# A change to a kernel

A Trainium2 kernel in raw Bass. Each change is traced through the code before it is run; then its result is given, and at the end why.

## The inputs

From the reference program:

~~~python
D_MODEL = 1024
BATCH = 1
SEQ = 256
DEPTH = 2
N_A_LAYERS = DEPTH // 2
N_B_LAYERS = DEPTH - N_A_LAYERS
ALPHA = (2.0 * DEPTH) ** 0.25
BETA = (8.0 * DEPTH) ** -0.25
LN_EPS = 1e-5
ROPE_THETA = 10000.0
NEG = -1e30
RET_HEADS = 4
RET_DK = D_MODEL // RET_HEADS
RET_DV = 2 * RET_DK
RET_CHUNK = 128
NSA_HEADS = 16
NSA_GROUPS = 4
NSA_REP = NSA_HEADS // NSA_GROUPS
NSA_DH = D_MODEL // NSA_HEADS
KV_W = NSA_GROUPS * NSA_DH
CMP_LEN = 32
CMP_STRIDE = 16
CMP_HIDDEN = 256
SLC_BLOCK = 64
SLC_TOPK = 16
WINDOW = 512
Q_BLOCK = 128
FORCE_BONUS = 1e3
N_EXPERTS = 16
N_EXPERT_GROUPS = 4
EXPERTS_PER_GROUP = N_EXPERTS // N_EXPERT_GROUPS
TOP_K = 2
D_EXPERT = 512
DEPTH_2 = 1
A_HEADS = 4
A_QK_DIM = 64
A_V_DIM = 2 * A_QK_DIM
A_WIDTH = A_HEADS * A_V_DIM
B_PAIRS = ((128, 1), (512, 4), (2048, 16))
B_GROUPS = len(B_PAIRS)
B_HEADS = 4
B_HEAD_DIM = 128
B_WIDTH = B_HEADS * B_HEAD_DIM
B_BLOCK = 128
A_Q_COLS = A_HEADS * 2 * A_QK_DIM
A_K_COLS = A_HEADS * 2 * A_QK_DIM
def setup_inputs(seed=0):
    out = dict(first_inputs(seed))
    for name, value in second_inputs(seed + 1).items():
        if name != "x":
            out[name + "_2"] = value
    return out
def setup_inputs(seed=0):
    import zlib
    import numpy as np
    out = dict(_drawn_inputs(seed))
    spreads = {}
    factors = {'cmp_pe_k': 8.0, 'cmp_k_w1': 3.35, 'cmp_k_w2': 3.041, 'conv_b_2': 7.004}
    for name, (base, spread) in spreads.items():
        noise = np.random.default_rng([zlib.crc32(name.encode()), seed]).standard_normal(out[name].shape)
        drawn = base * np.exp(spread * noise) if base else spread * noise
        out[name] = __import__('jax').numpy.asarray(drawn.astype(out[name].dtype))
    for name, factor in factors.items():
        out[name] = (out[name] * factor).astype(out[name].dtype)
    return out
~~~

## The kernel

This version passes the check below. Parts that the changes do not touch are left out, as marked.

~~~python
from contextlib import ExitStack
import concourse.bass as bass
from concourse import mybir
F32 = mybir.dt.float32
F32R = mybir.dt.float32r
I32 = mybir.dt.int32
ALU = mybir.AluOpType
ACT = mybir.ActivationFunctionType
AX = mybir.AxisListType
P = 128
D = 1024
SEQ = 256
TT = SEQ // P
DC = D // P
DEPTH = 2
ALPHA = (2.0 * DEPTH) ** 0.25
LN_EPS = 1e-5
RMS_EPS = 1e-6
NEG = -1e30
RET_H, RET_DK, RET_DV = 4, 256, 512
NSA_H, NSA_G, NSA_DH = 16, 4, 64
NSA_REP = NSA_H // NSA_G
CMP_LEN, CMP_STRIDE, CMP_HID = 32, 16, 256
N_CMP = (SEQ - CMP_LEN) // CMP_STRIDE + 1
E, E_GROUPS, D_EXP = 16, 4, 512
E_PER = E // E_GROUPS
A_H, A_DQK, A_DV = 4, 64, 128
B_PAIRS = ((128, 1), (512, 4), (2048, 16))
B_G, B_H, B_DH = 3, 4, 128
D_FF = 2816
FFC = D_FF // P
CONV_W = 3
KC = 4
BW = 512
RING = 6
AHEAD = 2
ROUND = 12582912.0
C_ID, C_ROW, C_BEFORE, C_ONES, C_COL, C_I16, C_I4, C_END = 0, 128, 384, 512, 640, 642, 658, 662
R_DECAY, R_COS, R_SIN, R_END = 0, 1536, 1792, 2048
N_MASK, N_CMASK, N_VALID, N_COS, N_SIN, N_END = 0, 512, 542, 544, 608, 672
B_MASK, B_CAUSAL, B_INV, B_END = 0, 1152, 1408, 1504
LAM_INIT = 0.8 - 0.6
class Order:
    def __init__(self, eng, sem):
        self.eng, self.sem, self.n = eng, sem, 0
    def __call__(self, ins):
        self.n += 1
        ins.then_inc(self.sem, 1)
    def wait(self):
        self.eng.wait_ge(self.sem, self.n)
    def then(self, ins):
        self(ins)
        self.wait()
class Linear:
    def __init__(self, b0, n0, n, groups, sources, peeled):
        self.b0, self.n0, self.n, self.groups, self.sources = b0, n0, n, groups, sources
        self.peeled = peeled
        self.looped = peeled < n // 3
class State:
    def __init__(self, name, inbox):
        self.name, self.inbox = name, inbox
        self.turn = self.stage = self.hand = self.unit = self.params = 0
        self.pt_a = self.pt_v = 0
def block_program(nc, a, out):
    with ExitStack() as ctx:
        def sem(name):
            return ctx.enter_context(nc.semaphore(name))
        cursor = [16512]
        def size_of(shape):
            size = 4
            for s in shape[1:]:
                size *= s
            return (size + 31) // 32 * 32
        def keep(name, shape, dt):
            t = nc.alloc_sbuf_tensor_at(name, shape, dt, offset=cursor[0])
            cursor[0] += size_of(shape)
            return t
# ... lines 78 to 83 left out
        X = keep("X", [P, TT, D], F32)
# ... lines 85 to 97 left out
            def __init__(self, at=arena):
                self.at = at
            def __call__(self, name, shape, dt=F32, at=None):
                if at is None:
                    at = self.at
                    self.at += size_of(shape)
                assert at + size_of(shape) <= nc.sbuf_usable_end, name
                return nc.alloc_sbuf_tensor_at(name, shape, dt, offset=at)
        PS = ctx.enter_context(nc.psum_tensor("PS", [P, 8, 512], F32))
        ident = cst[:, C_ID:C_ID + P]
        before = cst[:, C_BEFORE:C_BEFORE + P]
        ones = cst[:, C_ONES:C_ONES + P]
        A = Arena()
# ... lines 111 to 118 left out
        A = Arena()
# ... lines 120 to 140 left out
        A = Arena()
# ... lines 142 to 161 left out
        def attention_buffers(A, tag, at):
            t = A("scores_" + tag, [P, 2, 3, SEQ], at=at)
            pt = A("probsT_" + tag, [P, 2, 6, P], at=at + 6144)
            return t, pt, A("tops_" + tag, [P, 2, 4], at=at + 12288), A("sums_" + tag, [P, 4, 4], at=at + 12320), \
                A("coef_" + tag, [P, 2, 4], at=at + 12384), A("rec_" + tag, [P, 2, 4], at=at + 12416)
        n_att = attention_buffers(A, "n", dup_at)
        A = Arena()
# ... lines 169 to 184 left out
        A = Arena(part_at)
# ... lines 186 to 196 left out
        A = Arena()
# ... lines 198 to 206 left out
        stage_done = sem("stage_done")
# ... lines 208 to 211 left out
        x_in, consts_in, params_in = sem("x_in"), sem("consts_in"), sem("params_in")
        turned, turned_hi, turned_lo = sem("turned"), sem("turned_hi"), sem("turned_lo")
        vector_order, scalar_order = sem("vector_order"), sem("scalar_order")
        to_scalar, to_vector, to_tensor = sem("to_scalar"), sem("to_vector"), sem("to_tensor")
# ... lines 216 to 224 left out
            def __init__(self, tag, ring):
                (self.silu_done, self.h_done, self.gathered, self.xg_hi, self.xg_lo, self.h_turned, self.h_hi,
                 self.h_lo, self.y_hi, self.y_lo, self.wg_done, self.wg_out, self.pick_ready, self.pickT_ready,
                 self.scattered) = (sem(f"{n}_{tag}") for n in moe_names)
                self.raw_ready, self.hi_done, self.lo_done, self.block_used = ring
# ... lines 230 to 235 left out
        def linear(n, groups, sources, peeled=99):
            l = Linear(blocks[0], columns[0], n, groups, sources, peeled)
            blocks[0] += n * len(groups)
            columns[0] += n
            return l
        def plain(W, first=0):
            def sources(j, turn):
                at = first + BW * j + BW * 3 * turn
                wide = min(BW, W.shape[1] - first - BW * j) if isinstance(turn, int) else BW
                return [(W[:, bass.ds(at, wide)], 0, wide)]
            return sources
        def up_sources(j, turn):
            W = a["w_up_2"][0]
            if j < 10:
                at = (j // 2) * BW + D_FF * (j % 2)
                return [(W[:, at:at + BW], 0, BW)]
            return [(W[:, 5 * BW:D_FF], 0, BW // 2), (W[:, D_FF + 5 * BW:2 * D_FF], BW // 2, BW // 2)]
# ... lines 253 to 270 left out
        def stage_end(eng, st, stages=None):
            st.stage += 1
            eng.drain().then_inc(stage_done, 1)
            eng.wait_ge(stage_done, 3 * st.stage)
        def inbox(eng, st):
            st.hand += 1
            eng.wait_ge(st.inbox, st.hand)
        def hand(eng, s):
            eng.drain().then_inc(s, 1)
        def cols_loop(eng, l, body):
            if not l.looped:
                for j in range(l.n):
                    body(j, 0)
                return
            for j in range(3 * l.peeled):
                body(j, 0)
            with eng.Fori(l.peeled, l.n // 3) as turn:
                for j in range(3):
                    body(j, turn)
        def is_first(turn):
            return isinstance(turn, int) and turn == 0
        def ready_value(b, turn):
            extra = sum(1 for t in two_piece if t % RING == b % RING and t <= b)
            return 16 * (b // RING + 1 + extra) + 16 * turn
        def load_block(sp, s, b, turn, pieces):
            slot = b % RING
            if not is_first(turn) or b >= RING:
                sp.wait_ge(s.block_used, b - RING + 1 + RING * turn)
            for src, kc, at, wide in pieces:
                sp.dma_start(raw[:, slot, 0:kc, at:at + wide],
                             src.rearrange("(c p) n -> p c n", p=P)).then_inc(s.raw_ready[slot], 16)
        def split_hi(act, s, b, turn, kc=KC, wide=BW):
            slot = b % RING
            act.wait_ge(s.raw_ready[slot], ready_value(b, turn))
            nc.scalar.activation(whi[:, slot, 0:kc, 0:wide], raw[:, slot, 0:kc, 0:wide], ACT.Copy).then_inc(s.hi_done, 1)
        def split_lo(dve, s, b, turn, kc=KC, wide=BW):
            slot = b % RING
            dve.wait_ge(s.hi_done, b + 1 + RING * turn)
            nc.vector.tensor_tensor(wlo[:, slot, 0:kc, 0:wide], raw[:, slot, 0:kc, 0:wide], whi[:, slot, 0:kc, 0:wide],
                                    ALU.subtract).then_inc(s.lo_done, 1)
        def width_of(l, j, turn):
            return max(at + wide for _, at, wide in l.sources(j, turn))
        def linear_sync(sp, l):
            def body(j, turn):
                for kb, kc in enumerate(l.groups):
                    row = sum(l.groups[:kb]) * P
                    load_block(sp, sweep_first, l.b0 + len(l.groups) * j + kb, turn,
                               [(src[row:row + kc * P, :], kc, at, wide) for src, at, wide in l.sources(j, turn)])
            cols_loop(sp, l, body)
        def linear_tensor(pe, l, xh, xl, channels=False):
            nk = len(l.groups)
            def body(j, turn):
                p = j % 3
                if not is_first(turn) or j >= 3:
                    pe.wait_ge(acc_free, 2 * (l.n0 + j - 2) + 6 * turn)
                wide = width_of(l, j, turn)
                for kb, kc in enumerate(l.groups):
                    b = l.b0 + nk * j + kb
                    pe.wait_ge(lo_done, b + 1 + RING * turn)
                    c0, q = sum(l.groups[:kb]), b % RING
                    if channels:
                        for m in range(4):
                            for c in range(kc):
                                for i, (w, x) in enumerate(((whi, xh), (wlo, xh), (whi, xl))):
                                    last = nc.tensor.matmul(
                                        PS[:, 2 * p + m // 2, (m % 2) * SEQ:(m % 2 + 1) * SEQ],
                                        w[:, q, c, m * P:(m + 1) * P], x[:, c0 + c, :],
                                        start=(kb == 0 and c == 0 and i == 0 and m % 2 == 0),
                                        stop=(kb == nk - 1 and c == kc - 1 and i == 2), skip_group_check=True)
                    else:
                        for tt in range(TT):
                            for c in range(kc):
                                for i, (x, w) in enumerate(((xh, whi), (xh, wlo), (xl, whi))):
                                    last = nc.tensor.matmul(
                                        PS[:, 2 * p + tt, 0:wide], x[:, c0 + c, tt * P:(tt + 1) * P],
                                        w[:, q, c, 0:wide], start=(kb == 0 and c == 0 and i == 0),
                                        stop=(kb == nk - 1 and c == kc - 1 and i == 2))
                    last.then_inc(block_used, 1)
            cols_loop(pe, l, body)
        def linear_side(eng, l, split, evacuate=None, ahead=True):
            nk = len(l.groups)
            def take(j, turn):
                if evacuate is not None:
                    eng.wait_ge(block_used, l.b0 + nk * (j + 1) + RING * turn)
                    evacuate(j, turn)
            def body(j, turn):
                for kb, kc in enumerate(l.groups):
                    if nk * j + kb >= AHEAD or not is_first(turn):
                        split(eng, sweep_first, l.b0 + nk * j + kb, turn, kc, width_of(l, j, turn))
                if j > 0 or not is_first(turn):
                    take(j - 1, turn)
            cols_loop(eng, l, body)
            if ahead:
                for b in range(AHEAD):
                    split(eng, sweep_first, l.b0 + nk * l.n + b, 0)
            take(l.n - 1, 0)
        def scalar_evacuate(dst, func=ACT.Copy, scale=1.0):
            def evacuate(j, turn):
                for tt in range(TT):
                    o = dst[:, j + 3 * turn, tt, :] if is_first(turn) else dst[:, bass.ds(3 * turn + j, 1), tt, :]
                    src = PS[:, 2 * (j % 3) + tt, :]
                    if not is_first(turn):
                        src = src.unsqueeze(1)
                    nc.scalar.activation(o, src, func, scale=scale).then_inc(acc_free, 1)
            return evacuate
        def turn_tensor(pe, st, source, chunks):
            for c in range(0, chunks, 2):
                if c >= 16:
                    pe.wait_ge(turned_lo, st.turn - 7)
                st.turn += 1
                for i in range(2):
                    for tt in range(TT):
                        last = nc.tensor.transpose(
                            PS[:, (c // 2) % 8, i * SEQ + tt * P:i * SEQ + (tt + 1) * P], source(tt, c + i), ident)
                last.then_inc(turned, 1)
        def turn_scalar(act, st, hi, chunks):
            for c in range(0, chunks, 2):
                st.turn += 1
                act.wait_ge(turned, st.turn)
                nc.scalar.activation(hi[:, c:c + 2, :].rearrange("p c t -> p (c t)"), PS[:, (c // 2) % 8, :],
                                     ACT.Copy).then_inc(turned_hi, 1)
        def turn_vector(dve, st, hi, lo, chunks):
            for c in range(0, chunks, 2):
                st.turn += 1
                dve.wait_ge(turned_hi, st.turn)
                if lo is None:
                    nc.vector.drain().then_inc(turned_lo, 1)
                else:
                    nc.vector.tensor_tensor(lo[:, c:c + 2, :].rearrange("p c t -> p (c t)"), PS[:, (c // 2) % 8, :],
                                            hi[:, c:c + 2, :].rearrange("p c t -> p (c t)"),
                                            ALU.subtract).then_inc(turned_lo, 1)
        def root_scalar(act, st, cols):
            inbox(act, st)
            nc.scalar.activation(small[:, cols], small[:, cols], ACT.Sqrt).then_inc(to_vector, 1)
        def root_vector(dve, st, o, cols):
            hand(dve, to_scalar)
            inbox(dve, st)
            o.then(nc.vector.reciprocal(small[:, cols], small[:, cols]))
# ... lines 409 to 443 left out
        def ret_pairs():
            return [(0, 0), (0, 1), (1, 1)]
# ... lines 446 to 469 left out
        def retention_scalar(act, st):
            for h in range(RET_H):
                root_scalar(act, st, slice(8, 10))
                if h == 0:
                    nc.scalar.activation(ret_proj[:, 8:12, :, :], ret_proj[:, 8:12, :, :],
                                         ACT.Silu).then_inc(ret_gates, 1)
        def retention_vector(dve, st, o):
            def decay(h):
                dve.wait_ge(ret_scores, h + 1)
                if h >= 2:
                    dve.wait_ge(ret_pv, h - 1)
                nc.vector.tensor_tensor(ret_sd[:, h % 2].rearrange("p a b -> p (a b)"), PS[:, h % 2, 0:3 * P],
                                        ret_c[:, R_DECAY + 3 * P * h:R_DECAY + 3 * P * (h + 1)],
                                        ALU.mult).then_inc(ret_decayed, 1)
            def gated(h):
                dve.wait_ge(ret_gates, 1)
                dve.wait_ge(ret_out, 2 * (h + 1))
                for qt in range(TT):
                    o(nc.vector.tensor_tensor(ret_o[:, qt, h, :], ret_o[:, qt, h, :], ret_proj[:, 8 + h, qt, :],
                                              ALU.mult))
# ... lines 490 to 512 left out
        def residual_evacuate(o, factor):
            def evacuate(j, turn):
                for tt in range(TT):
                    x = X[:, tt, j * BW:(j + 1) * BW]
                    nc.vector.scalar_tensor_tensor(x, x, factor, PS[:, 2 * (j % 3) + tt, :], ALU.mult,
                                                   ALU.add).then_inc(acc_free, 1)
            return evacuate
# ... lines 520 to 545 left out
        def router_scalar(act, st):
            inbox(act, st)
            nc.scalar.activation(slot_of[0:E, 0, :], PS[0:E, 4, 0:SEQ], ACT.Sigmoid).then_inc(to_tensor, 1)
            inbox(act, st)
            nc.scalar.activation(affinity.rearrange("p t e -> p (t e)"), PS[:, 0, 0:TT * E],
                                 ACT.Copy).then_inc(to_vector, 1)
        def router_vector(dve, st, o):
            def wide(v, *shape):
                for _ in range(len(shape) - len(v.shape)):
                    v = v.unsqueeze(len(v.shape))
                return v.broadcast_to(list(shape))
# ... lines 557 to 617 left out
        def expert_blocks(layer, e):
            gate, up, down = (a[n][layer] for n in ("moe_w_gate", "moe_w_up", "moe_w_down"))
            def of(W):
                return W[e] if isinstance(e, int) else W[bass.ds(e, 1)].rearrange("a k n -> (a k) n")
            g, u, d = of(gate), of(up), of(down)
            half = KC * P
            return [g[0:half], g[half:], u[0:half], u[half:], d[:, BW:], d[:, 0:BW]]
        def experts_loop(eng, body):
            body(0, True, False)
            with eng.Fori(1, E - 1) as e:
                body(e, False, False)
            body(E - 1, False, True)
        def sweep_sync(sp, s, layer, b0):
            def body(e, first, last):
                for i, src in enumerate(expert_blocks(layer, e)):
                    if isinstance(e, int):
                        load_block(sp, s, b0 + RING * e + i, 0, [(src, KC, 0, BW)])
                    else:
                        load_block(sp, s, b0 + i, e, [(src, KC, 0, BW)])
            experts_loop(sp, body)
        def at_block(b0, i, e):
            return (b0 + i + RING * e, 0) if isinstance(e, int) else (b0 + i, e)
        def sweep_tensor(pe, s, b0, v0, second):
            def gather(v, half):
                for c in range(4 * half, 4 * half + 4):
                    for i, (x, tt) in enumerate(((xn_h, 0), (xn_l, 0), (xn_h, 1), (xn_l, 1))):
                        last = nc.tensor.matmul(PS[:, 6 + half, (c % 4) * P:(c % 4 + 1) * P],
                                                x[:, tt, c * P:(c + 1) * P], pick[:, tt, :],
                                                start=(i == 0), stop=(i == 3))
                last.then_inc(s.gathered, 1)
            def product(bank, b, turn, x0, xh, xl, start, stop):
                pe.wait_ge(s.lo_done, b + 1 + RING * turn)
                q = b % RING
                for c in range(KC):
                    for i, (x, w) in enumerate(((xh, whi), (xh, wlo), (xl, whi))):
                        last = nc.tensor.matmul(PS[:, bank, :], x[:, x0 + c, :], w[:, q, c, :],
                                                start=(start and c == 0 and i == 0),
                                                stop=(stop and c == KC - 1 and i == 2))
                last.then_inc(s.block_used, 1)
# ... lines 657 to 706 left out
            def xg(n, half):
                act.wait_ge(s.gathered, n)
                nc.scalar.activation(xg_h[:, 4 * half:4 * half + 4, :].rearrange("p c j -> p (c j)"),
                                     PS[:, 6 + half, :], ACT.Copy).then_inc(s.xg_hi, 1)
            def y(v, half, b, turn):
                act.wait_ge(s.block_used, b + 1 + RING * turn)
                nc.scalar.activation(y_h[:, half, :], PS[:, 5 - half, :], ACT.Identity,
                                     scale=w_slot[:, 0:1]).then_inc(s.y_hi, 1)
# ... lines 715 to 748 left out
            def xg(n, half):
                dve.wait_ge(s.xg_hi, n)
                nc.vector.tensor_tensor(xg_l[:, 4 * half:4 * half + 4, :].rearrange("p c j -> p (c j)"),
                                        PS[:, 6 + half, :],
                                        xg_h[:, 4 * half:4 * half + 4, :].rearrange("p c j -> p (c j)"),
                                        ALU.subtract).then_inc(s.xg_lo, 1)
            def y(n, half):
                dve.wait_ge(s.y_hi, n)
                nc.vector.scalar_tensor_tensor(y_l[:, half, :], PS[:, 5 - half, :], w_slot[:, 0:1], y_h[:, half, :],
                                               ALU.mult, ALU.subtract).then_inc(s.y_lo, 1)
            def selection(e):
                for tt in range(TT):
                    mine = slot_no[:, tt, e:e + 1] if isinstance(e, int) else slot_no[:, tt, bass.ds(e, 1)]
                    last = nc.vector.tensor_scalar(pick[:, tt, :], slots, mine, None, ALU.is_equal)
                last.then_inc(s.pick_ready, 1)
# ... lines 764 to 804 left out
            def __init__(self, tt, segs, masks, joint, scale, values, extra=None, finish=None):
                self.tt, self.segs, self.masks, self.joint, self.scale = tt, segs, masks, joint, scale
                self.values, self.extra, self.finish = values, extra, finish
                self.w = P * (tt + 1)
                self.blocks = len(segs) * (tt + 1)
                self.apart = len({q.start_partition() if callable(q.start_partition) else q.start_partition
                                  for q, _ in segs}) > 1
            def scores_at(self, i, k):
                bank, at = (k, 0) if self.apart else (k // 2, (k % 2) * SEQ)
                return PS[:, 2 * (i % 2) + bank, at:at + self.w]
# ... lines 815 to 933 left out
            def finish(i):
                dve.wait_ge(att_pv, u0 + i + 1)
                u = units[i]
                u.finish(o, u, PS[:, 6 + i % 2, :], sums[:, i % 4], rec[:, i % 2], coef[:, i % 2]).then_inc(att_out, 1)
# ... lines 938 to 956 left out
        def nsa_rotate(dve, o, x, heads):
            for tt in range(TT):
                cos, sin = (n_c[:, at + 32 * tt:at + 32 * tt + 32] for at in (N_COS, N_SIN))
                rope_vector(dve, o, x[:, tt, 0:heads * NSA_DH].rearrange("p (h b d) -> p h b d", h=heads, b=2),
                            cos, sin, heads, 32)
        def nsa_gates_vector(dve, o):
            for tt in range(TT):
                g = n_g48[:, tt, :].rearrange("p (h k) -> p k h", k=3)
                o(nc.vector.tensor_copy(n_gate[:, tt, 0, :], g[:, 1, :]))
                o(nc.vector.tensor_copy(n_gate[:, tt, 1, :], g[:, 2, :]))
                o(nc.vector.tensor_scalar(n_gate[:, tt, 2, :], g[:, 0, :], n_c[:, N_VALID + tt:N_VALID + tt + 1], None,
                                          ALU.mult))
        def nsa_double(i, copy):
            k, at = ((0, 0), (0, 256), (1, 0), (2, 0))[i]
            for tt in range(TT):
                src = n_kv[:, k, tt, at:at + 256].rearrange("p (g d) -> p g d", g=NSA_G)
                for b in range(2):
                    copy(n_dup[:, tt, i, :, b * NSA_DH:(b + 1) * NSA_DH], src)
# ... lines 975 to 1003 left out
        def compress_scalar(act, st):
            for k in range(2):
                inbox(act, st)
                nc.scalar.activation(cmp_g[0:60, k, :], PS[0:60, 1 + 3 * k, 0:CMP_HID],
                                     ACT.Gelu_apprx_tanh).then_inc(to_tensor, 1)
# ... lines 1009 to 1053 left out
        def square_scalar(act, st, src, scratch):
            for tt in range(TT):
                nc.scalar.activation(scratch[:, tt], src[:, tt], ACT.Square, accum_out=small[:, 8 + tt:9 + tt])
            hand(act, to_vector)
            root_scalar(act, st, slice(8, 10))
        def rms_vector(dve, st, o, n):
            inbox(dve, st)
            o(nc.vector.tensor_scalar(small[:, 8:10], small[:, 8:10], 1.0 / n, RMS_EPS, ALU.mult, ALU.add))
            root_vector(dve, st, o, slice(8, 10))
        def scaled_rows(dve, o, dst, src, gain):
            o.wait()
            for tt in range(TT):
                o(nc.vector.scalar_tensor_tensor(dst[:, tt, :], src[:, tt, :], small[:, 8 + tt:9 + tt],
                                                 gb[:, gain, :], ALU.mult, ALU.mult))
            o.wait()
# ... lines 1069 to 1098 left out
            def wrap():
                o.then(nc.vector.tensor_scalar(m, r, two_pi / 2, None, ALU.is_gt))
                o.then(nc.vector.scalar_tensor_tensor(r, m, -two_pi, r, ALU.mult, ALU.add))
                o.then(nc.vector.tensor_scalar(m, r, -two_pi / 2, None, ALU.is_lt))
                o.then(nc.vector.scalar_tensor_tensor(r, m, two_pi, r, ALU.mult, ALU.add))
# ... lines 1104 to 1109 left out
            def finish(o, u, bank, sums, rec, coef):
                o.then(nc.vector.reciprocal(rec[:, 0:2], sums[:, 0:2]))
                o.then(nc.vector.tensor_tensor(coef[:, 1:2], rec[:, 1:2], small[:, 40:41], ALU.mult))
                dst = a_o[:, u.tt, u.head, :]
                o.then(nc.vector.tensor_scalar(dst, bank[:, 0:P], rec[:, 0:1], None, ALU.mult))
                return nc.vector.scalar_tensor_tensor(dst, bank[:, P:2 * P], coef[:, 1:2], dst, ALU.mult, ALU.add)
# ... lines 1116 to 1127 left out
            def finish(o, u, bank, sums, rec, coef):
                o.then(nc.vector.reciprocal(rec[:, 0:1], sums[:, 0:1]))
                return nc.vector.tensor_scalar(b_o[:, u.tt, u.head, :], bank[:, 0:P], rec[:, 0:1], None, ALU.mult)
# ... lines 1131 to 1140 left out
                    u.head = h
                    units.append(u)
            return units
        def conv_coef(j, m):
            if j < 10:
                return 4 * (j // 2) + m + FFC * (j % 2)
            return 20 + m if m < 2 else FFC + 20 + m - 2
        def ff_place(j, m):
            return (j % 2, m) if j < 10 else (m // 2, m % 2)
        def ff_scalar(act, st):
            def evacuate(j, turn):
                if j % 2 == 0 and j > 0:
                    act.wait_ge(ff_product, j // 2)
                for m in range(4):
                    k, c = ff_place(j, m)
                    n = conv_coef(j, m)
                    last = nc.scalar.activation(
                        ff_u[:, k, c, :], PS[:, 2 * (j % 3) + m // 2, (m % 2) * SEQ:(m % 2 + 1) * SEQ], ACT.Identity,
                        scale=conv_c[:, 2, n:n + 1], bias=conv_c[:, 3, n:n + 1])
                    if m % 2:
                        last.then_inc(conv_first, 1)
                if j % 2 or j == 10:
                    pair, n = j // 2, 4 if j < 10 else 2
                    act.wait_ge(conv_done, 2 * (j + 1))
                    nc.scalar.activation(ff_u[:, 0, 0:n, :], ff_u[:, 0, 0:n, :],
                                         ACT.Gelu_apprx_tanh).then_inc(ff_gelu, 1)
                    act.wait_ge(ff_product, pair + 1)
                    nc.scalar.activation(ffT_h[:, 4 * pair:4 * pair + n, :], ff_a[:, 0:n, :],
                                         ACT.Copy).then_inc(ff_hi, 1)
            return evacuate
        def ff_vector(dve, st, o):
            def evacuate(j, turn):
                for half in range(2):
                    dve.wait_ge(conv_first, 2 * j + half + 1)
                    for tap in (1, 0):
                        for m in (2 * half, 2 * half + 1):
                            k, c = ff_place(j, m)
                            n = conv_coef(j, m)
                            late = 2 - tap
                            src = PS[:, 2 * (j % 3) + half, (m % 2) * SEQ:(m % 2 + 1) * SEQ]
                            dst = ff_u[:, k, c, late:SEQ]
                            last = nc.vector.scalar_tensor_tensor(dst, src[:, 0:SEQ - late], conv_c[:, tap, n:n + 1],
                                                                  dst, ALU.mult, ALU.add)
                            o(last)
                        o.wait()
                    nc.vector.drain().then_inc(conv_done, 1)
                    nc.vector.drain().then_inc(acc_free, 1)
                if j % 2 or j == 10:
                    pair, n = j // 2, 4 if j < 10 else 2
                    dve.wait_ge(ff_gelu, pair + 1)
                    if pair:
                        dve.wait_ge(ff_hi, pair)
                        o.wait()
                    nc.vector.tensor_tensor(ff_a[:, 0:n, :], ff_u[:, 0, 0:n, :], ff_u[:, 1, 0:n, :],
                                            ALU.mult).then_inc(ff_product, 1)
                    dve.wait_ge(ff_hi, pair + 1)
                    o(nc.vector.tensor_tensor(ffT_l[:, 4 * pair:4 * pair + n, :], ff_a[:, 0:n, :],
                                              ffT_h[:, 4 * pair:4 * pair + n, :], ALU.subtract))
            return evacuate
        def params(eng, st, loads):
            for dst, src in loads:
                st.params += 1
                if st.name == "scalar":
                    eng.dma_start(dst, src, allow_slow_non_contiguous=dst.dtype == I32).then_inc(params_in, 16)
        def row(v):
            return v.unsqueeze(0).broadcast_to([P, v.shape[0]])
        def norm_params(g, b=None):
            return [(gb[:, 0, :], row(g))] + ([(gb[:, 1, :], row(b))] if b is not None else [])
        def nsa_params():
            w2k = a["cmp_k_w2"].rearrange("(c p) d -> p c d", p=P)
            return [(cmp_w1[0][:, :, :], a["cmp_k_w1"].rearrange("(c p) n -> p c n", p=P))] + [
                (cmp_w2k[:, :, 0, :], w2k), (cmp_w2k[:, :, 1, :], w2k),
                (cmp_w2v[:, :, :], a["cmp_v_w2"].rearrange("(c p) d -> p c d", p=P))] + [
                (cmp_pe[0:CMP_LEN // 2, k, :], a[n].rearrange("(s b) d -> s (b d)", b=2))
                for k, n in enumerate(("cmp_pe_k", "cmp_pe_v"))]
        def a_params():
            return [(b_c[:, :], a["c_block"]), (pos_i[:, :], a["positions_2"].rearrange("a (t p) -> p (a t)", p=P)),
                    (lam_in[:, :, :].rearrange("p a d -> p (a d)"), row(a["diff_lambda_2"].rearrange("l a d -> (l a d)"))),
                    (head_g[:, :], row(a["diff_head_g_2"][0]))]
        def conv_params():
            return [(conv_in[0:2 * FFC, i, :], a["conv_w_2"][0, i].rearrange("(c p) -> c p", p=P))
                    for i in range(CONV_W)] + [
                (conv_in[0:2 * FFC, CONV_W, :], a["conv_b_2"][0].rearrange("(c p) -> c p", p=P))]
        def moe_layer_tensor(pe, st, layer):
            turn_tensor(pe, st, lambda tt, c: X[:, tt, c * P:(c + 1) * P], DC)
            pe.wait_ge(turned_lo, st.turn)
            router_tensor(pe, st)
            stage_end(pe, st)
            stage_end(pe, st)
            sweep_tensor(pe, sweep_first, moe_b0[layer], E * layer, 0)
            stage_end(pe, st)
            crowded = pe.value_load(flag_i[0:1, 0:1], min_val=0, max_val=1)
            with pe.If(crowded > 0):
                sweep_tensor(pe, sweep_second[layer], 0, 0, 1)
            stage_end(pe, st)
            stage_end(pe, st)
        def moe_layer_scalar(act, st, layer):
            params(act, st, norm_params(a["ln_ffn_g"][layer], a["ln_ffn_b"][layer]))
            turn_scalar(act, st, th, DC)
            nc.scalar.activation(xn_h[:, :, :], X[:, :, :], ACT.Copy).then_inc(to_vector, 1)
            router_scalar(act, st)
            stage_end(act, st)
            for i in range(4):
                nc.scalar.activation(slot_of[:, 2 * i:2 * i + 2, :].rearrange("p e t -> p (e t)"), PS[:, i, :], ACT.Copy)
            stage_end(act, st)
            sweep_scalar(act, sweep_first, moe_b0[layer], E * layer, 0)
            stage_end(act, st)
            crowded = act.value_load(flag_i[0:1, 0:1], min_val=0, max_val=1)
            with act.If(crowded > 0):
                sweep_scalar(act, sweep_second[layer], 0, 0, 1)
            stage_end(act, st)
            for b in range(AHEAD):
                split_hi(act, sweep_first, moe_b0[layer] + RING * E + b, 0)
            root_scalar(act, st, slice(8, 10))
            stage_end(act, st)
        def moe_layer_vector(dve, st, o, layer):
            params(dve, st, norm_params(a["ln_ffn_g"][layer], a["ln_ffn_b"][layer]))
            turn_vector(dve, st, th, tl, DC)
            inbox(dve, st)
            o(nc.vector.tensor_tensor(xn_l[:, :, :], X[:, :, :], xn_h[:, :, :], ALU.subtract))
            o(nc.vector.memset(zero_r[:, :].bitcast(F32), 0.0))
            router_vector(dve, st, o)
            stage_end(dve, st)
            for i in range(4, 8):
                o(nc.vector.tensor_copy(slot_of[:, 2 * i:2 * i + 2, :].rearrange("p e t -> p (e t)"), PS[:, i, :]))
            stage_end(dve, st)
            sweep_vector(dve, sweep_first, moe_b0[layer], E * layer, 0)
            stage_end(dve, st)
            crowded = dve.value_load(flag_i[0:1, 0:1], min_val=0, max_val=1)
            with dve.If(crowded > 0):
                sweep_vector(dve, sweep_second[layer], 0, 0, 1)
            stage_end(dve, st)
            for tt in range(TT):
                for half in range(2):
                    x = X[:, tt, half * BW:(half + 1) * BW]
                    o(nc.vector.scalar_tensor_tensor(x, x, ALPHA, PS[:, 2 * tt + half, :], ALU.mult, ALU.add))
            layer_norm_vector(dve, st, o)
            for b in range(AHEAD):
                split_lo(dve, sweep_first, moe_b0[layer] + RING * E + b, 0)
            stage_end(dve, st)
        def moe_layer_sync(sp, layer):
            sweep_sync(sp, sweep_first, layer, moe_b0[layer])
            sp.wait_ge(flag_ready, layer + 1)
            crowded = sp.value_load(flag_i[0:1, 0:1], min_val=0, max_val=1)
            with sp.If(crowded > 0):
                sp.wait_ge(block_used, moe_b0[layer] + RING * E)
                sweep_sync(sp, sweep_second[layer], layer, 0)
                sp.wait_ge(sweep_second[layer].block_used, RING * E)
        block = ctx.enter_context(nc.Block())
        def tokens(t):
            return lambda tt, c: t[:, tt, c * P:(c + 1) * P]
        def by_column(t, per=4):
            return lambda tt, c: t[:, c // per, tt, (c % per) * P:(c % per + 1) * P]
        @block.tensor
        def _(pe):
            st = State("tensor", to_tensor)
            def end():
                stage_end(pe, st)
            def turn(source, chunks):
                turn_tensor(pe, st, source, chunks)
                end()
            def product(l, xh, xl, channels=False):
                linear_tensor(pe, l, xh, xl, channels)
                end()
            end()
            turn(tokens(X), DC)
            product(l_ret_in, th, tl)
            turn(by_column(ret_proj), 16)
            retention_tensor(pe, st)
            end()
            turn(lambda tt, c: ret_o[:, tt, c // 4, (c % 4) * P:(c % 4 + 1) * P], 16)
            product(l_ret_out, ret_oTh, ret_oTl)
            end()
            moe_layer_tensor(pe, st, 0)
            turn(tokens(X), DC)
            product(l_nsa_kv, th, tl)
            product(l_nsa_in, th, tl)
            turn(lambda tt, c: n_dup[:, tt, c // 4, c % 4, :] if c < 16 else by_column(n_q)(tt, c - 16), 24)
            compress_tensor(pe, st)
            end()
            attention_tensor(pe, st, nsa_units(), n_att)
            end()
            turn(tokens(n_o), DC)
            product(l_nsa_out, th, tl)
            end()
            moe_layer_tensor(pe, st, 1)
            end()
            turn(tokens(hn), DC)
            product(l_a_in, th, tl)
            turn(by_column(a_proj), 8)
            attention_tensor(pe, st, a_units(), a_att)
            end()
            end()
            turn(lambda tt, c: a_o[:, tt, c, :], 4)
            product(l_b_in, th, tl)
            turn(by_column(b_proj), 24)
            attention_tensor(pe, st, b_units(), b_att)
            end()
            turn(lambda tt, c: b_o[:, tt, c, :], 4)
            product(l_gates, th, tl)
            product(l_a_out, oaT_h, oaT_l)
            product(l_b_out, obT_h, obT_l)
            turn(tokens(mix), DC)
            product(l_mix, th, tl)
            end()
            turn(tokens(hn), DC)
            for i in range(4):
                nc.tensor.transpose(PS[:, 0, 2 * FFC * i:2 * FFC * (i + 1)], conv_in[0:2 * FFC, i, :],
                                    cst[0:2 * FFC, C_ID:C_ID + 2 * FFC])
            end()
            end()
            product(l_up, th, tl, channels=True)
            product(l_down, ffT_h, ffT_l)
        @block.scalar
        def _(act):
            st = State("scalar", to_scalar)
            def end():
                stage_end(act, st)
            def turn(hi, chunks):
                turn_scalar(act, st, hi, chunks)
                end()
            def product(l, evacuate=None, ahead=True):
                linear_side(act, l, split_hi, evacuate, ahead)
                end()
            act.dma_start(X[:, :, :], a["x"].rearrange("b (t p) d -> p (b t) d", p=P)).then_inc(x_in, 16)
            act.dma_start(cst[:, :], a["c_keep"]).then_inc(x_in, 16)
            act.dma_start(ret_c[:, :], a["c_ret"]).then_inc(consts_in, 16)
            act.dma_start(rw[:, :, :], a["router_w"].rearrange("(c p) e -> p c e", p=P)).then_inc(consts_in, 16)
            act.dma_start(rb[:, :], row(a["router_b"])).then_inc(consts_in, 16)
            for b in range(AHEAD):
                split_hi(act, sweep_first, b, 0)
            end()
            turn(th, DC)
            product(l_ret_in, scalar_evacuate(ret_proj))
            params(act, st, norm_params(a["ln_mix_g"][0], a["ln_mix_b"][0]))
            turn(ret_qkT, 16)
            retention_scalar(act, st)
            end()
            turn(ret_oTh, 16)
            product(l_ret_out)
            root_scalar(act, st, slice(8, 10))
            end()
            moe_layer_scalar(act, st, 0)
            params(act, st, [(n_c[:, :], a["c_nsa"])])
            turn(th, DC)
            product(l_nsa_kv, scalar_evacuate(n_kv))
            def double(i):
                nsa_double(i, lambda dst, src: nc.scalar.activation(dst, src, ACT.Copy))
            def queries_and_gates(j, turn):
                for i in ((0, 1), (2,), ())[j]:
                    double(i)
                if j < 2:
                    scalar_evacuate(n_q, scale=NSA_DH ** -0.5)(j, turn)
                    return
                for tt in range(TT):
                    nc.scalar.activation(n_g48[:, tt, :], PS[:, 4 + tt, 0:3 * NSA_H],
                                         ACT.Sigmoid).then_inc(acc_free, 1)
            product(l_nsa_in, queries_and_gates)
            params(act, st, nsa_params())
            turn(n_T, 24)
            act.dma_start(cmp_w1[1][:, :, :],
                          a["cmp_v_w1"].rearrange("(c p) n -> p c n", p=P)).then_inc(value_w1_in, 16)
            compress_scalar(act, st)
            end()
            params(act, st, norm_params(a["ln_mix_g"][1], a["ln_mix_b"][1]))
            attention_scalar(act, st, nsa_units(), n_att)
            end()
            turn(th, DC)
            product(l_nsa_out)
            root_scalar(act, st, slice(8, 10))
            end()
            moe_layer_scalar(act, st, 1)
            params(act, st, norm_params(a["pre_mix_g_2"][0]) + a_params())
            square_scalar(act, st, X, hn)
            inbox(act, st)
            nc.scalar.activation(trig[:, 1].rearrange("p t f -> p (t f)"), ang[:, 0].rearrange("p t f -> p (t f)"),
                                 ACT.Sin)
            nc.scalar.activation(trig[:, 0].rearrange("p t f -> p (t f)"), ang[:, 1].rearrange("p t f -> p (t f)"),
                                 ACT.Sin)
            nc.scalar.activation(small[:, 44:46], small[:, 42:44], ACT.Exp).then_inc(to_vector, 1)
            end()
            turn(th, DC)
            product(l_a_in, scalar_evacuate(a_proj))
            turn(a_qkT, 8)
            attention_scalar(act, st, a_units(), a_att)
            end()
            root_scalar(act, st, slice(48, 56))
            end()
            turn(oaT_h, 4)
            product(l_b_in, scalar_evacuate(b_proj))
            params(act, st, norm_params(a["post_mix_g_2"][0]))
            turn(b_qkT, 24)
            attention_scalar(act, st, b_units(), b_att)
            end()
            turn(obT_h, 4)
            product(l_gates, scalar_evacuate(gates, ACT.Sigmoid))
            product(l_a_out)
            product(l_b_out)
            turn(th, DC)
            def mixed(j, turn):
                for tt in range(TT):
                    nc.scalar.activation(mix_t[:, tt, j * BW:(j + 1) * BW], PS[:, 2 * (j % 3) + tt, :],
                                         ACT.Copy).then_inc(acc_free, 1)
            params(act, st, [(gb[:, 1, :], row(a["pre_ffn_g_2"][0]))])
            product(l_mix, mixed)
            square_scalar(act, st, mix_t, mix)
            inbox(act, st)
            square_scalar(act, st, X, mix)
            end()
            params(act, st, conv_params() + norm_params(a["post_ffn_g_2"][0]))
            turn(th, DC)
            end()
            end()
            product(l_up, ff_scalar(act, st))
            def down(j, turn):
                for tt in range(TT):
                    nc.scalar.activation(ff_y[:, tt, j * BW:(j + 1) * BW], PS[:, 2 * (j % 3) + tt, :],
                                         ACT.Copy).then_inc(acc_free, 1)
            product(l_down, down, ahead=False)
            square_scalar(act, st, ff_y, ff_sq)
        @block.vector
        def _(dve):
            st = State("vector", to_vector)
            o = Order(dve, vector_order)
            def end():
                stage_end(dve, st)
            def turn(hi, lo, chunks):
                turn_vector(dve, st, hi, lo, chunks)
                end()
            def product(l, evacuate=None, ahead=True):
                linear_side(dve, l, split_lo, evacuate, ahead)
                end()
            dve.wait_ge(x_in, 2 * 16)
            o(nc.vector.tensor_copy(ident_r[:, :], ident))
            for b in range(AHEAD):
                split_lo(dve, sweep_first, b, 0)
            end()
            turn(th, tl, DC)
            dve.wait_ge(consts_in, 3 * 16)
            o.then(nc.vector.tensor_copy(rwh[:, :, :], rw[:, :, :]))
            o(nc.vector.tensor_tensor(rwl[:, :, :], rw[:, :, :], rwh[:, :, :], ALU.subtract))
            def rotate_behind(l, rotate, n):
                def evacuate(j, turn):
                    if is_first(turn) and 1 <= j <= n:
                        dve.wait_ge(acc_free, 2 * (l.n0 + j))
                        rotate(j - 1)
                return evacuate
            def rotate_ret(j):
                for tt in range(TT):
                    rope_vector(dve, o, ret_proj[:, j, tt, :].rearrange("p (h b d) -> p h b d", h=2, b=2),
                                ret_c[:, R_COS + P * tt:R_COS + P * (tt + 1)],
                                ret_c[:, R_SIN + P * tt:R_SIN + P * (tt + 1)], 2, P)
            product(l_ret_in, rotate_behind(l_ret_in, rotate_ret, 4))
            params(dve, st, norm_params(a["ln_mix_g"][0], a["ln_mix_b"][0]))
            turn(ret_qkT, None, 16)
            retention_vector(dve, st, o)
            end()
            turn(ret_oTh, ret_oTl, 16)
            product(l_ret_out, residual_evacuate(o, ALPHA))
            layer_norm_vector(dve, st, o)
            end()
            moe_layer_vector(dve, st, o, 0)
            params(dve, st, [(None, None)])
            turn(th, tl, DC)
            dve.wait_ge(params_in, 16 * st.params)
            product(l_nsa_kv, rotate_behind(l_nsa_kv, lambda j: nsa_rotate(dve, o, n_kv[:, j], 4), 2))
            def rotate_rest(j, turn):
                if j == 0:
                    nsa_rotate(dve, o, n_kv[:, 2], 4)
                    o.wait()
                    nsa_double(3, lambda dst, src: o(nc.vector.tensor_copy(dst, src)))
                else:
                    dve.wait_ge(acc_free, 2 * (l_nsa_in.n0 + j))
                    nsa_rotate(dve, o, n_q[:, j - 1], 8)
                if j == 2:
                    dve.wait_ge(acc_free, 2 * (l_nsa_in.n0 + 3))
                    nsa_gates_vector(dve, o)
            product(l_nsa_in, rotate_rest)
            turn(n_T, None, 24)
            params(dve, st, nsa_params())
            compress_vector(dve, st, o)
            end()
            params(dve, st, norm_params(a["ln_mix_g"][1], a["ln_mix_b"][1]))
            attention_vector(dve, st, o, nsa_units(), n_att)
            end()
            turn(th, tl, DC)
            product(l_nsa_out, residual_evacuate(o, ALPHA))
            layer_norm_vector(dve, st, o)
            end()
            moe_layer_vector(dve, st, o, 1)
            params(dve, st, norm_params(a["pre_mix_g_2"][0]) + a_params())
            rms_vector(dve, st, o, D)
            angles_vector(dve, st, o)
            o.then(nc.vector.tensor_tensor(lam_in[:, 0:3:2, :], lam_in[:, 0:3:2, :], lam_in[:, 1:4:2, :], ALU.mult))
            o.then(nc.vector.tensor_reduce(small[:, 42:44], lam_in[:, 0:3:2, :], AX.X, ALU.add))
            hand(dve, to_scalar)
            scaled_rows(dve, o, hn, X, 0)
            inbox(dve, st)
            o.then(nc.vector.tensor_tensor(small[:, 41:42], small[:, 45:46], small[:, 44:45], ALU.subtract))
            o.then(nc.vector.tensor_scalar(small[:, 40:41], small[:, 41:42], -LAM_INIT, None, ALU.add))
            end()
            turn(th, tl, DC)
            def rotate_a(j):
                for tt in range(TT):
                    rope_vector(dve, o, a_proj[:, j, tt, :].rearrange("p (h b d) -> p h b d", h=8, b=2),
                                trig[:, 0, tt, 0:32], trig[:, 1, tt, 0:32], 8, 32)
            product(l_a_in, rotate_behind(l_a_in, rotate_a, 2))
            turn(a_qkT, None, 8)
            attention_vector(dve, st, o, a_units(), a_att)
            end()
            heads_norm_vector(dve, st, o)
            end()
            turn(oaT_h, oaT_l, 4)
            def rotate_b(j):
                for tt in range(TT):
                    rope_vector(dve, o, b_proj[:, j, tt, :].rearrange("p (h b d) -> p h b d", h=4, b=2),
                                trig[:, 0, tt, 32:96], trig[:, 1, tt, 32:96], 4, 64)
            product(l_b_in, rotate_behind(l_b_in, rotate_b, 6))
            params(dve, st, norm_params(a["post_mix_g_2"][0]))
            turn(b_qkT, None, 24)
            attention_vector(dve, st, o, b_units(), b_att)
            end()
            turn(obT_h, obT_l, 4)
            product(l_gates)
            def gated_a(j, turn):
                for tt in range(TT):
                    nc.vector.tensor_tensor(mix[:, tt, j * BW:(j + 1) * BW], PS[:, 2 * (j % 3) + tt, :],
                                            gates[:, j, tt, :], ALU.mult).then_inc(acc_free, 1)
            def gated_b(j, turn):
                for tt in range(TT):
                    s = mix_t[:, tt, j * BW:(j + 1) * BW]
                    o.then(nc.vector.tensor_tensor(s, PS[:, 2 * (j % 3) + tt, :], gates[:, 2 + j, tt, :], ALU.mult))
                    m = mix[:, tt, j * BW:(j + 1) * BW]
                    nc.vector.tensor_tensor(m, m, s, ALU.add).then_inc(acc_free, 1)
            product(l_a_out, gated_a)
            product(l_b_out, gated_b)
            turn(th, tl, DC)
            params(dve, st, [(gb[:, 1, :], row(a["pre_ffn_g_2"][0]))])
            product(l_mix)
            dve.wait_ge(params_in, 16 * st.params)
            rms_vector(dve, st, o, D)
            scaled_rows(dve, o, mix_t, mix_t, 0)
            o.then(nc.vector.tensor_tensor(X[:, :, :], X[:, :, :], mix_t[:, :, :], ALU.add))
            hand(dve, to_scalar)
            rms_vector(dve, st, o, D)
            scaled_rows(dve, o, hn, X, 1)
            end()
            params(dve, st, conv_params() + norm_params(a["post_ffn_g_2"][0]))
            turn_vector(dve, st, th, tl, DC)
            dve.wait_ge(params_in, 16 * st.params)
            end()
            end()
            o(nc.vector.tensor_copy(conv_c[:, :, :].rearrange("p i c -> p (i c)"), PS[:, 0, 0:8 * FFC]))
            end()
            product(l_up, ff_vector(dve, st, o))
            product(l_down, ahead=False)
            rms_vector(dve, st, o, D)
            scaled_rows(dve, o, ff_y, ff_y, 0)
            nc.vector.tensor_tensor(X[:, :, :], X[:, :, :], ff_y[:, :, :], ALU.add).then_inc(out_ready, 1)
        @block.sync
        def _(sp):
            linear_sync(sp, l_ret_in)
            linear_sync(sp, l_ret_out)
            moe_layer_sync(sp, 0)
            for l in (l_nsa_kv, l_nsa_in, l_nsa_out):
                linear_sync(sp, l)
            moe_layer_sync(sp, 1)
            for l in (l_a_in, l_b_in, l_gates, l_a_out, l_b_out, l_mix, l_up, l_down):
                linear_sync(sp, l)
            sp.wait_ge(out_ready, 1)
            sp.dma_start(out.rearrange("b (t p) d -> p (b t) d", p=P), X[:, :, :]).then_inc(out_done, 16)
            sp.wait_ge(out_done, 16)
def shape_constants():
    import numpy as np
    f = np.float32
    i = np.arange(P)
    keep = np.zeros((P, C_END), f)
    keep[:, C_ID:C_ID + P] = np.eye(P)
    keep[:, C_ROW:C_ROW + 2 * P] = np.arange(2 * P)
    keep[:, C_BEFORE:C_BEFORE + P] = i[:, None] < i[None, :]
    keep[:, C_ONES:C_ONES + P] = 1.0
    keep[:, C_COL] = i
    keep[:, C_COL + 1] = i + P
    keep[:, C_I16:C_I16 + E] = np.arange(E)
    keep[:, C_I4:C_I4 + E_GROUPS] = np.arange(E_GROUPS)
    def inverse(d):
        return (f(10000.0) ** (-np.arange(0, d, 2, dtype=f) / f(d))).astype(f)
    def trig_of(d):
        ang = np.arange(SEQ, dtype=f)[:, None] * inverse(d)[None]
        return [t.astype(f).reshape(TT, P, -1).transpose(1, 0, 2).reshape(P, -1) for t in (np.cos(ang), np.sin(ang))]
# ... lines 1631 to 1640 left out
    def additive(seen):
        m = np.where(seen, 0.0, NEG).astype(f)
        return m[:P, :P], m[P:, :]
# ... lines 1644 to 1662 left out
INPUTS = ["x", "ret_w_in", "ret_w_out", "nsa_w_kv", "cmp_pe_k", "cmp_pe_v", "cmp_k_w1", "cmp_k_w2", "cmp_v_w1",
# ... lines 1664 to 1667 left out
def kernel(**inputs):
# ... lines 1669 to 1673 left out
    for name, value in list((n, inputs[n]) for n in INPUTS) + list(shape_constants().items()):
        v = np.ascontiguousarray(value)
        arrays[f"in_{name}"] = v
        aps[name] = nc.dram_tensor(f"in_{name}", v.shape, mybir.dt.from_np(v.dtype), kind="ExternalInput").ap()
    out = nc.dram_tensor("out_x", (1, SEQ, D), F32, kind="ExternalOutput").ap()
# ... lines 1679 to 1682 left out
~~~

## The check

Each version is built for the chip and then run in the instruction-level simulator with its race detector on. The run must end, and the outputs must be finite and agree with the reference within bounds. A version can fail by a data race, a semaphore race, a deadlock, NaN or inf, wrong values, a read of memory that it has not written, or a refusal by the build. The simulator fills memory that was never written with NaN and refuses most reads of bytes that still belong to an earlier tile.

## Change 1, to the kernel above

~~~diff
--- before.py
+++ after.py
@@ -1298,7 +1298,7 @@
                 stage_end(pe, st)
             def turn(source, chunks):
                 turn_tensor(pe, st, source, chunks)
-                end()
+                pe.wait_ge(turned_lo, st.turn)
             def product(l, xh, xl, channels=False):
                 linear_tensor(pe, l, xh, xl, channels)
                 end()
@@ -1344,6 +1344,7 @@
             product(l_mix, th, tl)
             end()
             turn(tokens(hn), DC)
+            end()
             for i in range(4):
                 nc.tensor.transpose(PS[:, 0, 2 * FFC * i:2 * FFC * (i + 1)], conv_in[0:2 * FFC, i, :],
                                     cst[0:2 * FFC, C_ID:C_ID + 2 * FFC])
@@ -1358,7 +1359,6 @@
                 stage_end(act, st)
             def turn(hi, chunks):
                 turn_scalar(act, st, hi, chunks)
-                end()
             def product(l, evacuate=None, ahead=True):
                 linear_side(act, l, split_hi, evacuate, ahead)
                 end()
@@ -1451,6 +1451,7 @@
             turn(th, DC)
             end()
             end()
+            end()
             product(l_up, ff_scalar(act, st))
             def down(j, turn):
                 for tt in range(TT):
@@ -1466,7 +1467,6 @@
                 stage_end(dve, st)
             def turn(hi, lo, chunks):
                 turn_vector(dve, st, hi, lo, chunks)
-                end()
             def product(l, evacuate=None, ahead=True):
                 linear_side(dve, l, split_lo, evacuate, ahead)
                 end()
~~~

### Trace

1. The diff by hunk.
 - Tensor `turn`: `end()` becomes `pe.wait_ge(turned_lo, st.turn)`.
 - Tensor tail: an `end()` is added between the last `turn(tokens(hn), DC)` and the `conv_in` transposes into bank 0.
 - Scalar `turn`: `end()` removed.
 - Scalar tail: one `end()` added before `product(l_up, ...)`.
 - Vector `turn`: `end()` removed.
 - Touched: `stage_done`, `turned_lo`, PS banks 0-7, the hi/lo buffers.

2. Do the barriers still pair? `stage_end` waits for `3 * st.stage`, one increment per engine. Tensor and scalar each call `turn` 13 times and lose 13 ends, then regain one. Vector calls `turn` 12 times; its last pass is a direct `turn_vector` followed by `end()`, so it loses 12. All three lose 12 net. At the tail, tensor has end, transposes, end, end; scalar end, end, end; vector end, end, copy, end. Three each, with the copy still in the third stage. Counts agree.

3. Does the new PE wait have the right value? `st.turn` rises once per pair on each engine. First turn, 8 chunks: values 1 to 4, and PE waits for 4. The 16-chunk turn takes it to 12, wait 12. Vector increments once per pair, either on the subtract or on the drain. `moe_layer_tensor` already waits this way, so its increments are in the same count. In the 24-chunk turn, c=16 waits for `st.turn - 7`, the first pair of that turn. Only vector increments `turned_lo`, so no other increment meets the wait.

4. Could PE write a bank still being read? After the turn, `linear_tensor` writes banks 0-5 for j=0..2 with no `acc_free` wait. The last `turned_lo` follows vector's subtract on that bank, and that waited for `turned_hi`, raised by the scalar copy. With `lo is None`, the drain comes after `turned_hi`, so the scalar read is finished. Both readers of every bank are done, and `xh`, `xl` are written.

5. Are banks free when a turn begins? The preceding line in each case is a product, `end()` or `moe_layer_tensor`, all finishing with a barrier. No turn directly follows another.

6. Can scalar run ahead and harm vector's pending lo work? Scalar leaves once `turned` is full, so all transposes have completed (the Trainium skill's TensorE page says matmuls complete in program order, and a transpose is one). Vector may still read PS and hi and write lo. Scalar next runs `split_hi`, on `raw` and `whi`; the load of `raw` waits for `block_used`. Its evacuations wait for `block_used`, which PE raises only after `turned_lo`. `retention_scalar` and `compress_scalar` begin at `inbox`. The start of `attention_scalar` is left out.

7. The `cmp_w1[1]` DMA used to sit behind the barrier after `turn(n_T, 24)`. Does it overwrite something live? Its address is left out. If it covers `n_dup` or `n_q`, their readers were the PE transposes, completed under scalar's wait for the 12th pair. Vector's part of this turn is only drains, and earlier vector work ended in the product's barrier. The order holds for either source.

8. Can a later parameter DMA satisfy an earlier `params_in` wait? After the mix turn, scalar issues `gb[:, 1, :]` without the barrier. Vector's wait after `l_mix` counts both outstanding loads. The `n_c` wait follows vector's turn, before `l_nsa_kv`; scalar's next `params` follows two product barriers. The conv loads have no later batch. The wait in `compress_vector` is left out, but scalar's next batch follows that stage's `end()`. Old readers of `gb[:, 1, :]` finished stages before.

9. Does losing a drain expose a same-engine read? The Vector page says order on the engine does not make a read-after-write safe. After a turn, vector does `rwh` through `o.then`, `split_lo` behind `hi_done`, or a phase function. None printed reads `tl`. Scalar likewise reads `raw` or PS, not the fresh `th`. `o` operations before a turn were drained by the barrier in front of it.

10. The tail: vector waits for `params_in` before its first `end()`, and PE transposes `conv_in` after its matching one. Bank 0 of the `hn` turn is read out by then.

11. Nothing printed breaks. The riskiest new access is PE's first product matmul into banks 0-5 with no barrier, closed by `pe.wait_ge(turned_lo, st.turn)`. The remaining doubt lies in unseen starts of attention, retention and compression. The forecast is a pass.

Verdict before the run: it passes the check (chance of passing: 90 in 100).

### Result

The version passed the check.

## Why change 1 passed

A near version failed with a data race:

~~~text
RaceCondition: Single-core race (core 0)
READ(conv_in_154) without proper synchronization with prior op WRITE(conv_in_154) that updates params_in to 368, but this READ only waited on params_in >= 352. The prior op is SDMA packets on HWDGE queue of Activation (qActDynamicHW) engines 0,1,2,3,4,5,6,7,8,9,10 (#28 on engine 0).
Prior Instruction I-8248 : ACT DMACopy wait:S[stage_done]>=96 out=[dt.float32@conv_in_154_set:[[512, 44], [1, 128]]] in=[dt.float32@in_conv_w_2_set:[[128, 44], [1, 128]]] queue=qActDynamicHW mode=Copy oob_is_err=True cce_op=AluOpType.bypass single_packet=False ant_dge_precooked=True  update:S[params_in]+=16
[cut]
~~~

From that version to this one:

~~~diff
--- before.py
+++ after.py
@@ -1345,4 +1345,5 @@
             end()
             turn(tokens(hn), DC)
+            end()
             for i in range(4):
                 nc.tensor.transpose(PS[:, 0, 2 * FFC * i:2 * FFC * (i + 1)], conv_in[0:2 * FFC, i, :],
@@ -1449,4 +1450,5 @@
             params(act, st, conv_params() + norm_params(a["post_ffn_g_2"][0]))
             turn(th, DC)
+            end()
             end()
             end()
~~~

The weakest place is the tail. Replacing the barrier in `turn` with `pe.wait_ge(turned_lo, st.turn)` orders the transposes of `hn`, but it says nothing about the `conv_in` loads.

Only vector's `dve.wait_ge(params_in, 16 * st.params)` covers those loads, and it stands after `turn_vector`. The tensor `end()` added before the `conv_in` transposes pairs with vector's `end()` after that wait. The scalar `end()` supplies the third increment of this stage.

The near version lacks both calls. Its message shows the first conv load raising `params_in` to 368 while the reader is covered only to 352. Recounting the printed batches, 2+2+1+6+2+2+5+1+1 gives 22 loads, so 352 is vector's wait after `product(l_mix)`, and load 23 (368) is the first of `conv_params()`. The message is cut before the reader's name; it is likely a PE transpose of `conv_in`.

The rule comes from the code and the message: `turned_lo` does not imply `params_in`. With both added, each engine has three tail barriers, so the copy to `conv_c` also stays one barrier behind the transposes. That every other removed barrier was replaceable is supported by the pass in the simulator only.

On a chip. No chip run of this version is shown, and a pass in the simulator leaves that open.

The trace in hindsight. The forecast was right. Step 10 decided it: vector waits for `params_in` before its first `end()`, and PE reads `conv_in` after the matching one. Step 2's counts hold on recount: 13 tensor and 13 scalar turns with one `end()` regained each, 12 vector turns, so 12 net everywhere and three barriers in the tail.

Step 9 is false in "Scalar likewise reads `raw` or PS": after `turn(ret_qkT, 16)`, `retention_scalar` also reads `small` and `ret_proj[:, 8:12, :, :]`. Neither is the turn's output, so its conclusion stands.

Steps 6, 7, 8 and 9 leaned on left-out bodies or addresses (attention starts, the place of `cmp_w1[1]`, `compress_vector`, phase functions). The pass settles these for the simulator only.

To carry over. When an all-engine barrier is replaced by a wait on one semaphore, list every other wait that the barrier passed on, such as a DMA wait held by another engine. Check that each later reader still gets it, and recount the barriers per engine.
